# A change to a kernel

A Trainium2 kernel in raw Bass. Each change is traced through the code before it is run; then its result is given, and at the end why.

## The inputs

From the reference program:

~~~python
D_MODEL = 1024
BATCH = 1
SEQ = 256
DEPTH = 1
NORM_EPS = 1e-6
GDN_HEADS = 4
GDN_HEAD_DIM = 128
GDN_WIDTH = GDN_HEADS * GDN_HEAD_DIM
GDN_CONV = 4
GDN_CHUNK = 64
NSA_HEADS = 8
NSA_KV_GROUPS = 2
NSA_GROUP_HEADS = NSA_HEADS // NSA_KV_GROUPS
NSA_HEAD_DIM = 64
NSA_WIDTH = NSA_HEADS * NSA_HEAD_DIM
NSA_KV_WIDTH = NSA_KV_GROUPS * NSA_HEAD_DIM
CMP_BLOCK = 32
CMP_STRIDE = 16
CMP_HIDDEN = 128
SEL_BLOCK = 64
SEL_COUNT = 16
WINDOW = 512
Q_BLOCK = 128
ROPE_THETA = 500000.0
ROPE_DIM = NSA_HEAD_DIM // 4
FORCED_SCORE = 1000.0
NEG_INF = -1e30
FFN_HIDDEN = -(-8 * D_MODEL // (3 * 256)) * 256
IN_SIZES = (3 * GDN_WIDTH, GDN_WIDTH, GDN_HEADS, GDN_HEADS,
            NSA_WIDTH, NSA_KV_WIDTH, NSA_KV_WIDTH, NSA_KV_WIDTH, NSA_KV_WIDTH, NSA_KV_WIDTH, NSA_KV_WIDTH,
            3 * NSA_HEADS, D_MODEL, D_MODEL)
IN_WIDTH = 4 * GDN_WIDTH + 2 * GDN_HEADS + NSA_WIDTH + 6 * NSA_KV_WIDTH + 3 * NSA_HEADS + 2 * D_MODEL
D_MIX = D_MODEL
HEAD_DIM = 64
TOP_K = 2
def setup_inputs(seed=0):
    out = dict(first_inputs(seed))
    for name, value in second_inputs(seed + 1).items():
        if name != "x":
            out[name + "_2"] = value
    return out
def setup_inputs(seed=0):
    import zlib
    import numpy as np
    out = dict(_drawn_inputs(seed))
    spreads = {}
    factors = {'cmp_pos_k': 8.0,
     'cmp_pos_v': 5.399,
     'f_b_in_2': 2.828,
     'f_freq_2': 3.152,
     'norm2_g_2': 3.166,
     'b_group_2': 5.32,
     'b_router_2': 6.145,
     'final_g_2': 2.954}
    for name, (base, spread) in spreads.items():
        noise = np.random.default_rng([zlib.crc32(name.encode()), seed]).standard_normal(out[name].shape)
        drawn = base * np.exp(spread * noise) if base else spread * noise
        out[name] = jnp.asarray(drawn.astype(out[name].dtype))
    for name, factor in factors.items():
        out[name] = (out[name] * factor).astype(out[name].dtype)
    return out
~~~

## The kernel

This version passes the check below. Parts that the changes do not touch are left out, as marked.

~~~python
from contextlib import ExitStack
import concourse.bass as bass
from concourse import mybir
F32 = mybir.dt.float32
I32 = mybir.dt.int32
ALU = mybir.AluOpType
ACT = mybir.ActivationFunctionType
AX_X = mybir.AxisListType.X
P = 128
T = 256
NB = T // P
D = 1024
KT = D // P
# ... lines 14 to 28 left out
N_FC = FFN // FC
DH2 = 512
NHT = DH2 // P
# ... lines 32 to 38 stand in the diff
BANK = 512
TWO_PI = 6.283185307179586
ROUND_MAGIC = 12582912.0
# ... lines 42 to 56 left out
C_ONE = C_POS + 2 * CMP_A
# ... lines 58 to 63 left out
R_BIAS = R_FIN2 + D
R_IOTA = R_BIAS + N_GRP + N_EXP
R_BIG = R_IOTA + 64
N_ROWS = R_BIG + N_EXP
# ... lines 68 to 92 left out
def since(stage, n):
    return PLACE.get(stage, (stage, 0))[1] + n
# ... lines 95 to 102 left out
def spread(ap, axis, n):
    ap = ap.unsqueeze(axis)
    shape = list(ap.shape)
    shape[axis] = n
    return ap.broadcast_to(shape)
def two_layer_program(nc, dram, dump=None):
    with ExitStack() as ctx:
        sig = Signals(nc, ctx)
        def sb(name, *shape, dt=F32):
            return ctx.enter_context(nc.sbuf_tensor("sb_" + name, [P, *shape], dt))[:]
        ps = ctx.enter_context(nc.psum_tensor("ps", [P, 8, BANK], F32))[:]
        ring = sb("ring", SLOTS, 4096)
        squares = sb("squares", N_SQ, P)
        cols = sb("cols", N_COLS)
        rows = sb("rows", N_ROWS)
        x = sb("x", NB, D)
        hT = sb("hT", KT, T)
        stat = sb("stat", 16)
        own = sb("own", 6, 1024)
        raw = sb("raw", CT, T + TAPS - 1)
        silu_z = sb("silu_z", NB, 512)
        nsa = sb("nsa", NB, N_HEADS64, NSA_D)
        merge = sb("merge", NB, 2, D)
# ... lines 126 to 129 left out
        raw_flat = raw.rearrange("p c t -> p (c t)")
# ... lines 131 to 180 left out
        gatedT = ctx.enter_context(nc.sbuf_tensor("sb_gatedT", [P, 2, NB, FC // P, P], F32))[:]
# ... lines 182 to 192 left out
        nsa_flat = nsa.rearrange("p b h d -> p (b h d)")
        gatedT_flat = gatedT.rearrange("p i b f n -> p (i b f n)")
# ... lines 195 to 202 left out
        m_unit = [merge_flat[:, n * 1024:(n + 1) * 1024] for n in range(4)]
# ... lines 204 to 214 left out
        root_hy, root_fo = m_unit[3], gatedT_flat
        route = lambda n, w: raw_flat[:, n:n + w].rearrange("p (b e) -> p b e", b=NB)
        logits = route(0, 72)
        l_grp, l_exp = logits[:, :, 0:N_GRP], logits[:, :, N_GRP:]
        eq4, one_grp, eq, one1, one2, chosen = route(72, 8), route(80, 8), route(88, 64), route(152, 64), route(216, 64), route(280, 64)
        best = route(344, 2)
        ex = route(352, 10)
        shift, slot_of = route(368, 64), route(432, 64)
        vec = lambda n, w: raw_flat[:, n:n + w]
        over_ends = [vec(500, N_EXP), vec(532, N_EXP)]
        more, counts, base = vec(564, N_EXP), vec(596, N_EXP), vec(628, N_EXP)
        steps = vec(660, 7 * N_EXP).rearrange("p (e m) -> p e m", m=7)
        table_cmp = vec(900, 16 * N_EXP).rearrange("p (i e) -> p i e", e=N_EXP)
        table = vec(1420, 17)
# ... lines 229 to 234 stand in the diff
        down_part = own[:, 2, :]
        hgT = own[:, 1, 0:256].rearrange("p (k c) -> p k c", c=CAP)
        pick = [own[:, 3, 512 + 64 * n:576 + 64 * n].rearrange("p (b c) -> p b c", b=NB) for n in range(2)]
        pick_tmp = [own[:, 3, 640 + 32 * n:672 + 32 * n] for n in range(3 * NB)]
        zero = own[:, 3, 832:960]
        pick4 = [own[:, 4, 256 * n:256 * (n + 1)].rearrange("p (b j c) -> p b j c", b=NB, j=4) for n in range(2)]
        pickT = own[:, 4, 512:768].rearrange("p (b t) -> p b t", b=NB)
# ... lines 242 to 248 stand in the diff
            def gather(par):
                for b in range(NB):
                    for j in range(4):
                        m = pe.matmul(ps[group(j), 0, 0:256], pick[par][:, b, :], xn[:, b, j * 256:(j + 1) * 256],
                                      start=(b == 0), stop=(b == NB - 1))
                return m
            def turn(bank, part):
                for c in range(2):
                    m = pe.transpose(ps[:, bank, c * P:(c + 1) * P], part[:, c * P:(c + 1) * P], ident)
# ... lines 258 to 268 stand in the diff
                turn(3, gu_part)
                for b in range(NB):
                    m = pe.transpose(ps[:, 3, 256 + b * P:256 + (b + 1) * P], pick4[par][:, b].rearrange("p j c -> p (j c)"), ident)
                return m
            def down(slot):
                w = ring[:, slot, :].rearrange("p (f n) -> p f n", n=D)
                for half in range(2):
                    for j in range(4):
# ... lines 277 to 287 stand in the diff
            iota = rows[:, R_IOTA:R_IOTA + CAP]
            for b in range(NB):
                hit, hit_w, other_w = pick_tmp[3 * b:3 * b + 3]
                dve.tensor_scalar(hit, iota, slots_of[:, b:b + 1], None, ALU.is_equal)
                link(dve.tensor_scalar(hit_w, iota, slots_of[:, b:b + 1], weights[:, b:b + 1], ALU.is_equal, ALU.mult))
                at = NB + b
                dve.scalar_tensor_tensor(pick[par][:, b, :], iota, slots_of[:, at:at + 1], hit, ALU.is_equal, ALU.add)
                link(dve.tensor_scalar(other_w, iota, slots_of[:, at:at + 1], weights[:, at:at + 1], ALU.is_equal, ALU.mult))
                link(dve.tensor_tensor(hit_w, hit_w, other_w, ALU.add))
                dve.tensor_copy(pick4[par][:, b], spread(hit_w, 1, 4))
            return dve.tensor_scalar(slots_of, slots_of, -float(CAP), None, ALU.add)
# ... lines 299 to 301 left out
        def chain(eng, name):
            count = [0]
            def link(ins):
                count[0] += 1
                ins.then_inc(sig(name), 1)
                eng.wait_ge(sig(name), count[0])
# ... lines 308 to 310 left out
        def arrived(eng, what):
            slot, use = where[what]
            eng.wait_ge(sig(f"slot{slot}_loaded"), 16 * use)
# ... lines 314 to 320 left out
        def _(sp):
            for b in range(NB):
                sp.dma_start(x[:, b, :], dram["x"][:, b, :]).then_inc(sig(f"x{b}_loaded"), 16)
            sp.dma_start(squares, dram["squares"]).then_inc(sig("const_loaded"), 16)
            sp.dma_start(cols, dram["cols"]).then_inc(sig("const_loaded"), 16)
            for n, what in enumerate(stream):
                slot, use = where[what]
# ... lines 328 to 331 left out
                if kind == "w_in" and i == 6:
                    dst = dst.rearrange("p (k n) -> p k n", n=BANK)[:, :, 0:288]
                    src = dram["w_in"][i][:, :, 0:288]
                elif kind == "w_in":
                    src = dram["w_in"][i].rearrange("p k n -> p (k n)")
                elif kind == "cmp":
                    src = dram["cmp_w1"].rearrange("p v a n -> p (v a n)")
                elif kind == "branch":
                    src = dram["w_branch"][i].rearrange("p k n -> p (k n)")
                else:
                    src = dram["w_out"][i].rearrange("p k n -> p (k n)")
                sp.dma_start(dst, src).then_inc(sig(f"slot{slot}_loaded"), 16)
                if n == 1:
                    sp.dma_start(rows, dram["rows"]).then_inc(sig("rows_loaded"), 16)
                    sp.dma_start(rope, dram["rope"]).then_inc(sig("nsa_const_loaded"), 16)
                    sp.dma_start(vis, dram["vis"]).then_inc(sig("nsa_const_loaded"), 16)
                    sp.dma_start(cmp_w2, dram["cmp_w2"]).then_inc(sig("nsa_const_loaded"), 16)
                    sp.dma_start(emb, dram["emb"]).then_inc(sig("filter_small_loaded"), 16)
                    sp.dma_start(filt_in, dram["filt_in"]).then_inc(sig("filter_small_loaded"), 16)
                    sp.dma_start(filt_mid, dram["filt_mid"].rearrange("p a n -> p (a n)")).then_inc(sig("filter_small_loaded"), 16)
                    sp.dma_start(w_route, dram["w_route"]).then_inc(sig("mix_const_loaded"), 16)
            sp.wait_ge(sig("o_made"), N_CHUNK)
            for name, dst in (("dft_fwd", own[:, 0, :]), ("dft_bwd", own[:, 1, :]), ("decay", own[:, 4, :])):
                sp.dma_start(dst, dram[name].rearrange("p a n -> p (a n)")).then_inc(sig("filter_loaded"), 16)
            sp.dma_start(filt_out, dram["filt_out"]).then_inc(sig("filter_loaded"), 16)
            wait_used(sp, ("branch", 0))
            def load_gate_up(s):
                sp.dma_start(ring[:, s.par, :], dram["w_gu"][s.n].rearrange("p k h n -> p (k h n)"))\
                  .then_inc(sig(f"gu{s.par}_loaded"), 16)
            def load_down(s):
                sp.dma_start(ring[:, 2, s.par * 2048:(s.par + 1) * 2048], dram["w_dn"][s.n].rearrange("p f n -> p (f n)"))\
                  .then_inc(sig(f"dn{s.par}_loaded"), 16)
            load_gate_up(Step(0))
            wait_used(sp, ("branch", 1))
            for name, dst in (("dft_inv", own[:, 2, :]), ("dft_time", own[:, 3, :])):
                sp.dma_start(dst, dram[name].rearrange("p a n -> p (a n)")).then_inc(sig("mix_const_loaded"), 16)
# ... lines 368 to 387 left out
            for c, slot in enumerate(IN2_SLOTS):
                if c == 3:
                    sp.wait_ge(sig("gu_made"), 2 * (N_FC - 1))
                sp.dma_start(ring[:, slot, :], dram["w_in2"][c].rearrange("p k n -> p (k n)")).then_inc(sig(f"slot{slot}_loaded"), 16)
# ... lines 392 to 414 stand in the diff
            with sp.If(n_over > 0):
                with sp.Fori(0, n_over) as i:
                    sp.wait_ge(sig("over_next"), i + 1)
                    expert = sp.value_load(table_i[0:1, bass.ds(i, 1)], min_val=0, max_val=N_EXP - 1)
# ... lines 419 to 427 stand in the diff
            pool.wait_ge(sig("const_loaded"), 32)
            for t in (inv, invT):
                pool.tensor_copy(t.rearrange("p b h n -> p (b h) n"), spread(ident, 1, NB * H_GDN)).then_inc(sig("inverse_started"), 1)
# ... lines 431 to 434 left out
        def _(pe):
            def transposes(bank, sources, signal):
                for n, s in enumerate(sources):
                    m = pe.transpose(ps[:, bank, n * P:(n + 1) * P], s, ident)
                m.then_inc(sig(signal), 1)
            def turn_rows(tok, ready, signal, first_free=None):
# ... lines 441 to 705 left out
            for ct in range(NHT):
                for n in range(4):
                    b, d = n // 2, n % 2
                    one = C_ONE + (1 if (b, d) == (0, 1) else 0)
# ... lines 710 to 718 left out
            def gate_up(s, first=False):
                pe.wait_ge(sig(f"gu{s.par}_loaded"), 16 * s.turns)
                w = ring[:, s.par, :].rearrange("p (k n) -> p k n", n=BANK)
                if not first:
                    pe.wait_ge(sig("gatedT_ready"), s.n - 1)
                for b in range(NB):
                    if first:
                        pe.wait_ge(sig("h2_ready"), since("h2_ready", 4))
                    for k in range(KT):
                        m = pe.matmul(ps[:, 2 * s.par + b, :], hT[:, k, b * P:(b + 1) * P], w[:, k, :],
                                      start=(k == 0), stop=(k == KT - 1))
                    m.then_inc(sig("gu_made"), 1)
# ... lines 731 to 776 left out
            def project_hyena(n):
                pr = HYENA_PAIRS[n]
                slot = IN2_SLOTS[pr // 2]
# ... lines 780 to 834 left out
            pe.wait_ge(sig("prod_ready"), since("prod_ready", 1))
# ... lines 836 to 847 left out
            pe.wait_ge(sig("hy_normed"), since("hy_normed", 1))
            project_mixed(every, range(0, 2), y_hy, False, False)
            pe.wait_ge(sig("hy_normed"), since("hy_normed", 2))
            for b in range(NB):
                project_mixed([(b, 0), (b, 1)], range(2, 4), y_hy, False, True).then_inc(sig("out2_made"), 1)
# ... lines 853 to 857 left out
            n = N_GRP + N_EXP
            for b in range(NB):
                pe.wait_ge(sig("h4_ready"), since("h4_ready", 2 * b + 2))
                for k in range(KT):
                    m = pe.matmul(ps[:, 4, b * n:(b + 1) * n], hT[:, k, b * P:(b + 1) * P], w_route[:, k, :], start=(k == 0), stop=(k == KT - 1))
# ... lines 863 to 869 left out
            gather, turn_item_rows, item_gate_up, turn_gate_up, item_down, scatter = item_steps(pe)
            pe.wait_ge(sig("zero_ready"), since("zero_ready", 1))
# ... lines 872 to 885 stand in the diff
                pe.wait_ge(sig("gu_part_ready"), n + 1)
                turn_gate_up(par).then_inc(sig("gate_up_turned"), 1)
                if not last:
                    pe.wait_ge(sig("rows_part_ready"), n + 2)
                    turn_item_rows(1 - par).then_inc(sig("item_rows_turned"), 1)
                pe.wait_ge(sig("act_ready"), n + 1)
# ... lines 892 to 907 stand in the diff
                with pe.Fori(0, n_over) as i:
                    pe.wait_ge(sig("over_vector"), 6 * i + 1)
                    gather(0).then_inc(sig("over_tensor"), 1)
                    pe.wait_ge(sig("over_vector"), 6 * i + 2)
# ... lines 912 to 918 stand in the diff
                    item_down(ITEM_SLOTS[0][2]).then_inc(sig("over_tensor"), 1)
                    pe.wait_ge(sig("over_vector"), 6 * i + 6)
                    scatter(True, True).then_inc(sig("over_tensor"), 1)
        @block.scalar
        def _(act):
            link = chain(act, "act_chain")
            def root(values, ready, n, done):
                act.wait_ge(sig(ready), since(ready, n))
                act.activation(values, values, ACT.Sqrt).then_inc(sig(done), 1)
            root(stat[:, 0:NB], "row_mean", 1, "row_root")
            act.wait_ge(sig("raw_padded"), 1)
            for pr in range(6):
                act.wait_ge(sig("qkv_projected"), pr + 1)
                act.activation(raw[:, 2 * pr:2 * pr + 2, TAPS - 1:], ps[:, 4 + pr % 4, :].rearrange("p (c t) -> p c t", t=T),
                               ACT.Copy).then_inc(sig("qkv_out"), 1)
# ... lines 934 to 936 left out
            for b in range(NB):
                columns_out(b, silu_z[:, b, :], ACT.Silu).then_inc(sig("projected_out"), 1)
# ... lines 939 to 944 left out
            for b in range(NB):
                columns_out(4 + b, flat[:, b, 512:1024], ACT.Copy).then_inc(sig("projected_out"), 1)
            for b in range(NB):
# ... lines 948 to 950 left out
                act.activation(ctl[:, b, 28:32], ps[:, 2 + b, 284:288], ACT.Copy).then_inc(sig("projected_out"), 1)
# ... lines 952 to 955 left out
            act.activation(small[:, 64:68], rows[:, R_ALOG:R_ALOG + 4], ACT.Exp).then_inc(sig("softplus_ready"), 1)
# ... lines 957 to 960 left out
            def merge_gates(first, end):
                for n in range(first, end):
                    branch, half, b = (n - 8) // 4, (n - 8) // 2 % 2, n % 2
                    columns_out(n, merge[:, b, branch, half * BANK:(half + 1) * BANK], ACT.Sigmoid).then_inc(sig("projected_out"), 1)
# ... lines 965 to 1067 left out
            for src, ready, total in ((x[:, 0, :], 1, 0), (merge[:, 0, 0, :], 2, 4), (x[:, 1, :], 3, 1)):
# ... lines 1069 to 1071 left out
                act.activation(hT_flat[:, 0:1024], src, ACT.Square, accum_out=stat[:, total:total + 1]).then_inc(sig("x3_squared"), 1)
# ... lines 1073 to 1075 left out
            act.activation(kernF.rearrange("p f n -> p (f n)"), ps[:, 0:4, :].rearrange("p f n -> p (f n)"), ACT.Copy).then_inc(sig("kernF_ready"), 1)
            for b in range(NB):
                act.activation(x[:, b, :], merge[:, b, 0, :], ACT.Copy, scale=stat[:, b:b + 1]).then_inc(sig("x3_ready"), 1)
            act.wait_ge(sig("u2_padded"), 1)
            def hyena_out(n):
                pr = HYENA_PAIRS[n]
                act.wait_ge(sig("u2_projected"), n + 1)
                act.activation(u2[:, 2 * pr:2 * pr + 2, 1:T + 1], ps[:, 4 + n % 4, :].rearrange("p (c t) -> p c t", t=T),
                               ACT.Copy).then_inc(sig("u2_out"), 1)
            for b in range(NB):
                act.wait_ge(sig("four_projected"), since("four_projected", b + 1))
                act.activation(u_four[:, b, :], ps[:, b, :], ACT.Copy).then_inc(sig("four_ready"), 1)
            hyena_out(0)
            hyena_out(1)
            for ct in range(NHT):
                act.wait_ge(sig("four1_made"), since("four1_made", ct + 1))
                act.activation(four1[:, ct, :], ps[:, ct, :], ACT.Copy).then_inc(sig("four1_ready"), 1)
# ... lines 1093 to 1095 left out
            act.activation(y_fo, ps[:, 0:2, :].rearrange("p b (c t) -> p (b c) t", t=T), ACT.Copy).then_inc(sig("y_fo_ready"), 1)
# ... lines 1097 to 1102 left out
            for b in range(NB):
                act.wait_ge(sig("z_turned"), since("z_turned", b + 1))
                act.activation(z_tok[:, b, :], ps[:, 6 + b, :], ACT.Copy).then_inc(sig("z_tok_ready"), 1)
            for f in range(4):
                act.wait_ge(sig("zF_made"), since("zF_made", f + 1))
                act.activation(zF[:, f, :], ps[:, f, :], ACT.Copy).then_inc(sig("zF_ready"), 1)
# ... lines 1109 to 1111 left out
                part = root_hy[:, n * BANK:(n + 1) * BANK]
                act.wait_ge(sig("hy_mean"), since("hy_mean", n + 1))
                act.activation(part, part, ACT.Sqrt).then_inc(sig("hy_root"), 1)
# ... lines 1115 to 1120 stand in the diff
                act.wait_ge(sig("gathered"), n + 1)
                act.activation(rows_part, ps[:, 0, 0:256], ACT.Copy).then_inc(sig("rows_part_ready"), 1)
            def item_out(n, last=False):
                act.wait_ge(sig("item_gu_made"), n + 1)
                act.activation(gu_part, ps[:, 2, 0:256], ACT.Copy).then_inc(sig("gu_part_ready"), 1)
                if not last:
# ... lines 1127 to 1129 left out
                act.wait_ge(sig("item_down_made"), n + 1)
                act.activation(down_part[:, 0:BANK], ps[:, 1, :], ACT.Copy).then_inc(sig("down_scalar"), 1)
            rows_part_out(0)
            with act.Fori(0, N_EXP - 1) as n:
                item_out(n)
            item_out(N_EXP - 1, last=True)
            act.wait_ge(sig("table_ready"), since("table_ready", 1))
            n_over = act.value_load(table_i[0:1, 16:17], min_val=0, max_val=16)
            with act.If(n_over > 0):
                with act.Fori(0, n_over) as i:
                    act.wait_ge(sig("over_tensor"), 6 * i + 4)
# ... lines 1141 to 1143 left out
        def _(dve):
            link = chain(dve, "dve_chain")
            rows_scaled = [0]
            def row_scales(src, junk, ready=None):
                for b in range(NB):
                    if ready:
                        dve.wait_ge(sig(ready[b][0]), ready[b][1])
                    link(dve.tensor_tensor_reduce(junk, src[:, b, :], src[:, b, :], 1.0, 0.0, ALU.mult, ALU.add, stat[:, b:b + 1]))
                dve.tensor_scalar(stat[:, 0:NB], stat[:, 0:NB], 1.0 / D, EPS, ALU.mult, ALU.add).then_inc(sig("row_mean"), 1)
                rows_scaled[0] += 1
                dve.wait_ge(sig("row_root"), rows_scaled[0])
                link(dve.reciprocal(stat[:, 0:NB], stat[:, 0:NB]))
# ... lines 1156 to 1164 left out
            for b in range(NB):
                dve.tensor_scalar(merge[:, b, 0, :], x[:, b, :], stat[:, b:b + 1], None, ALU.mult).then_inc(sig("x_normed"), 1)
# ... lines 1167 to 1169 left out
            for k in range(TAPS):
                for ct in range(CT):
                    tap = cols[:, C_CONV + k * CT + ct:C_CONV + k * CT + ct + 1]
                    src = raw[:, ct, k:k + T]
# ... lines 1174 to 1348 left out
            for c in range(N_CHUNK):
# ... lines 1350 to 1358 left out
                if c < N_CHUNK - 1:
# ... lines 1360 to 1362 left out
                    for h in range(H_GDN):
# ... lines 1364 to 1366 left out
                        else:
                            last = exp_gc[:, b, h, r.stop - 1:r.stop]
# ... lines 1369 to 1436 left out
            root1, root2, scale = stat[:, 0:NB], stat[:, 4:4 + NB], stat[:, 8:8 + NB]
# ... lines 1438 to 1489 left out
            dve.tensor_tensor(prodF[:, im, :], prodF[:, im, :], cross, ALU.add).then_inc(sig("prod_ready"), 1)
# ... lines 1491 to 1500 left out
            for n in range(2):
                dve.wait_ge(sig("hy_root"), since("hy_root", n + 1))
                head_norms(y_hy[:, 2 * n:2 * n + 2], root_hy[:, n * BANK:(n + 1) * BANK], C_MIXG + 2 * n).then_inc(sig("hy_normed"), 1)
            dve.wait_ge(sig("x3_ready"), NB)
            for b in range(NB):
                dve.wait_ge(sig("out2_made"), since("out2_made", b + 1))
# ... lines 1507 to 1513 stand in the diff
                wide = lambda v: v.broadcast_to([P, NB, n])
                link(dve.tensor_reduce(best, values, AX_X, ALU.max))
                link(dve.tensor_tensor(tmp, values, wide(best), ALU.is_equal))
                link(dve.tensor_tensor(tmp, tmp, big, ALU.mult))
                link(dve.tensor_reduce(first, tmp, AX_X, ALU.min))
                link(dve.tensor_tensor(out, big, wide(first), ALU.is_equal))
            dve.wait_ge(sig("logits_made"), since("logits_made", 1))
            n = N_GRP + N_EXP
            for b in range(NB):
                ins = dve.scalar_tensor_tensor(logits[:, b, :], ps[:, 4, b * n:(b + 1) * n], stat[:, b:b + 1], rows[:, R_BIAS:R_BIAS + n],
# ... lines 1524 to 1526 left out
            link(dve.tensor_tensor(ex[:, :, 0:N_GRP], l_grp, best.broadcast_to([P, NB, N_GRP]), ALU.subtract))
            in_group = lambda b: spread(one_grp[:, b, :], 2, EPG)
            by_group = lambda v, b: v[:, b, :].rearrange("p (g e) -> p g e", e=EPG)
            link(dve.tensor_scalar(eq4, one_grp, -1.0, -NEG, ALU.add, ALU.mult))
            for b in range(NB):
                link(dve.tensor_tensor(by_group(l_exp, b), by_group(l_exp, b), in_group(b), ALU.mult))
                link(dve.tensor_tensor(by_group(l_exp, b), by_group(l_exp, b), spread(eq4[:, b, :], 2, EPG), ALU.add))
            first_best(l_exp, N_EXP, eq, one1)
            link(dve.tensor_copy(second, best))
            link(dve.scalar_tensor_tensor(l_exp, one1, 2 * NEG, l_exp, ALU.mult, ALU.add))
# ... lines 1537 to 1545 stand in the diff
            w1 = weights[:, 0:NB].rearrange("p (b e) -> p b e", e=1)
# ... lines 1547 to 1580 stand in the diff
            def activation_out():
                return dve.tensor_tensor(actT.rearrange("p (h c) s -> p c h s", h=2),
                                         silu_g.rearrange("p (c h s) -> p c h s", c=2, h=2), by_tile(ps[:, 3, 0:256])[:, :, 2:4, :], ALU.mult)
# ... lines 1584 to 1588 left out
            def item_vector(par, n, picks=True, last=False):
# ... lines 1590 to 1592 left out
                if not last:
                    item_rows_out(n + 1)
                dve.wait_ge(sig("item_down_made"), n + 1)
# ... lines 1596 to 1606 left out
                    dve.wait_ge(sig("pick_chain"), self.n)
            pick_link = Links()
            item_picks(dve, pick_link, 0).then_inc(sig("picked"), 1)
# ... lines 1610 to 1626 stand in the diff
            with dve.If(n_over > 0):
                with dve.Fori(0, n_over) as i:
                    over_link.n = i * PICK_LINKS + N_EXP * PICK_LINKS
                    item_picks(dve, over_link, 0).then_inc(sig("over_vector"), 1)
                    dve.wait_ge(sig("over_tensor"), 6 * i + 1)
                    dve.tensor_copy(rows_part, ps[:, 0, 0:256]).then_inc(sig("over_vector"), 1)
                    dve.wait_ge(sig("over_tensor"), 6 * i + 2)
                    rows_out().then_inc(sig("over_vector"), 1)
                    dve.wait_ge(sig("over_tensor"), 6 * i + 3)
# ... lines 1636 to 1639 left out
                    dve.wait_ge(sig("over_tensor"), 6 * i + 5)
                    dve.tensor_copy(down_part, halves(1)).then_inc(sig("over_vector"), 1)
                    dve.wait_ge(sig("over_tensor"), 6 * i + 6)
# ... lines 1643 to 1647 left out
            for b in range(NB):
                dve.scalar_tensor_tensor(merge[:, b, 0, :], x[:, b, :], stat[:, b:b + 1], rows[:, R_FIN2:R_FIN2 + D], ALU.mult, ALU.mult)\
                   .then_inc(sig("out_ready"), 1)
# ... lines 1651 to 1700 left out
    add = np.where(vis > 0, 0, NEG)
# ... lines 1702 to 1704 left out
def _layout(np, x):
    f = lambda n: np.asarray(x[n], np.float32)
    feat = lambda v: v.reshape(-1, P).T
    tiles = lambda w: w.reshape(w.shape[0] // P, P, w.shape[1]).transpose(1, 0, 2)
# ... lines 1709 to 1729 left out
    to = np.arange(2 * n_blocks)[None]
    add = ((i[:, None] // 64 == to // n_blocks) & (i[:, None] % 32 == to % n_blocks)).astype(np.float32)
    pos = [f(n)[0].reshape(CMP_A, P).T for n in ("cmp_pos_k", "cmp_pos_v")]
    one = np.ones((P, 2), np.float32)
    one[0, 1] = 0
# ... lines 1735 to 1753 left out
def kernel(**inputs):
# ... lines 1755 to 1759 left out
    dram = {k: nc.dram_tensor(k, a.shape, F32, kind="ExternalInput").ap() for k, a in arrays.items()}
    dram["out"] = nc.dram_tensor("out", (P, NB, D), F32, kind="ExternalOutput").ap()
# ... lines 1762 to 1764 left out
~~~

## The check

Each version is built for the chip and then run in the instruction-level simulator with its race detector on. The run must end, and the outputs must be finite and agree with the reference within bounds. A version can fail by a data race, a semaphore race, a deadlock, NaN or inf, wrong values, a read of memory that it has not written, or a refusal by the build. The simulator fills memory that was never written with NaN and refuses most reads of bytes that still belong to an earlier tile.

## Change 1, to the kernel above

~~~diff
--- before.py
+++ after.py
@@ -32,7 +32,7 @@
 N_EXP, N_GRP, EPG = 32, 4, 8
 DE = 512
 CAP = 32
-MAX_ITEMS = 2 * T // CAP + N_EXP
+FAR = 65536.0
 EPS = 1e-6
 NEG = -1e30
 SLOTS = 6
@@ -229,6 +229,8 @@
         first, second = vec(1440, NB).rearrange("p (b e) -> p b e", e=1), vec(1442, NB).rearrange("p (b e) -> p b e", e=1)
         slots_of = vec(1444, 2 * NB)
         weights = vec(1448, 2 * NB)
+        slots_beyond = vec(1452, 2 * NB)
+        rank_count = vec(1456, 96)
         table_i = sb("table_i", 17, dt=I32)
         xn = merge[:, :, 0, :]
         rows_part, gu_part = (own[:, 0, n * 256:(n + 1) * 256] for n in range(2))
@@ -242,7 +244,14 @@
         silu_g = own[:, 4, 768:896]
         actT = own[:, 4, 896:1024].rearrange("p (f c) -> p f c", c=CAP)
         by_tile = lambda turned: turned.rearrange("p (c j s) -> p c j s", c=2, j=4)
-        ITEM_SLOTS = ((3, 4, 5), (1, 0, 2))
+        ITEM_SLOTS = ((4, 5, 3), (1, 0, 2))
+        FIRST_SLOTS = (3, 4, 5)
+        SPARE_ITEM = 2
+        SPARE = ([nsa_flat[:, k * DE:(k + 1) * DE] for k in range(5)] + [raw_flat[:, 1556 + k * DE:1556 + (k + 1) * DE] for k in range(3)],
+                 [m_unit[1][:, 0:DE], m_unit[1][:, DE:], m_unit[3][:, 0:DE], m_unit[3][:, DE:], gatedT_flat[:, 0:DE], gatedT_flat[:, DE:],
+                  silu_z[:, 0, :], silu_z[:, 1, :]])
+        def gate_up_tiles(slots):
+            return [[ring[:, slot, k * DE:(k + 1) * DE] for k in range(KT)] for slot in slots[0:2]]
         def item_steps(pe):
             def group(j):
                 return slice(CAP * j, CAP * (j + 1))
@@ -258,11 +267,10 @@
                 return m
             def turn_rows(par):
                 return turn(1, rows_part)
-            def gate_up(par, slots):
-                w = [ring[:, slots[n], :].rearrange("p (k n) -> p k n", n=DE) for n in range(2)]
+            def gate_up(w):
                 for k in range(KT):
                     for j in range(4):
-                        m = pe.matmul(ps[group(j), 2, 0:256], hgT[:, k, :], w[j // 2][:, k, (j % 2) * 256:(j % 2 + 1) * 256],
+                        m = pe.matmul(ps[group(j), 2, 0:256], hgT[:, k, :], w[j // 2][k][:, (j % 2) * 256:(j % 2 + 1) * 256],
                                       start=(k == 0), stop=(k == KT - 1))
                 return m
             def turn_gate_up(par):
@@ -277,11 +285,13 @@
                         m = pe.matmul(ps[group(j), 1 + half, :], actT[:, j, :], w[:, j, half * BANK:(half + 1) * BANK],
                                       start=True, stop=True)
                 return m
-            def scatter(start, stop):
+            def scatter(start, stop, signal=None):
                 for b in range(NB):
                     for half in range(2):
                         m = pe.matmul(ps[:, 4 + 2 * b + half, :], pickT[:, b, :], down_part[:, half * BANK:(half + 1) * BANK],
                                       start=start, stop=stop, skip_group_check=True)
+                    if signal:
+                        m.then_inc(sig(signal), 1)
                 return m
             return gather, turn_rows, gate_up, turn_gate_up, down, scatter
         def item_picks(dve, link, par):
@@ -392,23 +402,44 @@
             for half, slot in enumerate(OUT2_SLOTS):
                 sp.wait_ge(sig("gu_made" if half == 0 else "down_made"), 2 * N_FC if half == 0 else N_FC)
                 sp.dma_start(ring[:, slot, :], dram["w_out2"][half].rearrange("p k n -> p (k n)")).then_inc(sig(f"slot{slot}_loaded"), 16)
-            def load_item(par, expert, done=None, first=False):
-                for n, slot in enumerate(ITEM_SLOTS[par]):
-                    if first and n == 1:
-                        sp.wait_ge(sig("out2_made"), since("out2_made", 2))
-                    if done is not None and n == 0:
-                        sp.wait_ge(sig("item_gu_made"), done)
-                    if done is not None and n == 2:
-                        sp.wait_ge(sig("item_down_made"), done)
-                    src = dram["w_exp"][expert].rearrange("p i n -> p (i n)")[:, n * 4096:(n + 1) * 4096] if isinstance(expert, int) \
-                        else dram["w_exp"][bass.ds(expert, 1)].rearrange("e p i n -> p (e i n)")[:, n * 4096:(n + 1) * 4096]
-                    sp.dma_start(ring[:, slot, :], src).then_inc(sig(f"item{par}_{n}_loaded"), 16)
+            def load_part(par, expert, n, slot):
+                src = dram["w_exp"][expert].rearrange("p i n -> p (i n)")[:, n * 4096:(n + 1) * 4096] if isinstance(expert, int) \
+                    else dram["w_exp"][bass.ds(expert, 1)].rearrange("e p i n -> p (e i n)")[:, n * 4096:(n + 1) * 4096]
+                sp.dma_start(ring[:, slot, :], src).then_inc(sig(f"item{par}_{n}_loaded"), 16)
+            def load_item(par, expert, parts=range(3)):
+                for n in parts:
+                    if n == 0:
+                        sp.wait_ge(sig("item_gu_made"), expert - 1)
+                    if n == 2:
+                        sp.wait_ge(sig("item_down_made"), expert - 1)
+                    load_part(par, expert, n, ITEM_SLOTS[par][n])
+            def load_spare(n, first, end, to):
+                src = dram["w_exp"][SPARE_ITEM].rearrange("p i n -> p (i n)")[:, n * 4096 + first * DE:n * 4096 + end * DE]
+                sp.dma_start(to, src).then_inc(sig("spare_loaded"), 16)
             sp.wait_ge(sig("u2_projected"), 6)
-            load_item(0, 0)
-            load_item(1, 1, first=True)
-            with sp.Fori(0, N_EXP // 2 - 1) as i:
-                for par in range(2):
-                    load_item(par, 2 * i + par + 2, 2 * i + par + 1)
+            for n, slot in enumerate(FIRST_SLOTS):
+                load_part(0, 0, n, slot)
+            load_part(1, 1, 0, ITEM_SLOTS[1][0])
+            sp.wait_ge(sig("prod_ready"), since("prod_ready", 1))
+            load_spare(0, 0, 5, nsa_flat[:, 0:5 * DE])
+            load_spare(0, 5, 8, raw_flat[:, 1556:1556 + 3 * DE])
+            load_spare(1, 4, 6, gatedT_flat)
+            sp.wait_ge(sig("hy_normed"), since("hy_normed", 2))
+            load_spare(1, 0, 2, m_unit[1])
+            load_spare(1, 2, 4, m_unit[3])
+            sp.wait_ge(sig("out2_made"), since("out2_made", 2))
+            load_part(1, 1, 1, ITEM_SLOTS[1][1])
+            load_part(1, 1, 2, ITEM_SLOTS[1][2])
+            load_spare(1, 6, 8, silu_z.rearrange("p b n -> p (b n)"))
+            sp.wait_ge(sig("item_gu_made"), 1)
+            load_part(0, SPARE_ITEM, 2, ITEM_SLOTS[0][2])
+            load_part(0, 4, 0, ITEM_SLOTS[0][0])
+            load_item(1, 3)
+            load_item(0, 4, (1, 2))
+            with sp.Fori(0, (N_EXP - 6) // 2) as i:
+                for k in range(2):
+                    load_item(1 - k, 2 * i + 5 + k)
+            load_item(1, N_EXP - 1)
             sp.wait_ge(sig("table_ready"), since("table_ready", 1))
             sp.wait_ge(sig("item_down_made"), N_EXP)
             n_over = sp.value_load(table_i[0:1, 16:17], min_val=0, max_val=16)
@@ -419,9 +450,10 @@
                     for n, slot in enumerate(ITEM_SLOTS[0]):
                         sp.dma_start(ring[:, slot, :], dram["w_exp"][bass.ds(expert, 1)].rearrange("e p i n -> p (e i n)")[:, n * 4096:(n + 1) * 4096])\
                           .then_inc(sig("over_loaded"), 16)
-            sp.wait_ge(sig("out_ready"), NB)
-            sp.dma_start(dram["out"], merge[:, :, 0, :]).then_inc(sig("out_stored"), 16)
-            sp.wait_ge(sig("out_stored"), 16)
+            for b in range(NB):
+                sp.wait_ge(sig("out_ready"), b + 1)
+                sp.dma_start(dram["out"][:, b, :], merge[:, b, 0, :]).then_inc(sig("out_stored"), 16)
+            sp.wait_ge(sig("out_stored"), 16 * NB)
         @block.gpsimd
         def _(pool):
             pool.memset(raw[:, :, 0:TAPS - 1], 0.0).then_inc(sig("raw_padded"), 1)
@@ -872,14 +904,15 @@
             for bank in range(4, 8):
                 pe.matmul(ps[:, bank, :], zero, squares[:, 0:4, :].rearrange("p a n -> p (a n)"), start=True, stop=False, skip_group_check=True)
             pe.wait_ge(sig("picked"), 1)
+            pe.wait_ge(sig("xn_ready"), NB)
             gather(0).then_inc(sig("gathered"), 1)
             pe.wait_ge(sig("rows_part_ready"), 1)
             turn_item_rows(0).then_inc(sig("item_rows_turned"), 1)
-            def item(par, n, turn, last=False):
+            def item(par, n, tiles, gu_loaded, down_slot, turn, last=False):
                 pe.wait_ge(sig("hg_ready"), n + 1)
-                for k in range(2):
-                    pe.wait_ge(sig(f"item{par}_{k}_loaded"), 16 * turn)
-                item_gate_up(par, ITEM_SLOTS[par]).then_inc(sig("item_gu_made"), 1)
+                for name, count in gu_loaded:
+                    pe.wait_ge(sig(name), count)
+                item_gate_up(tiles).then_inc(sig("item_gu_made"), 1)
                 if not last:
                     pe.wait_ge(sig("picked"), n + 2)
                     gather(1 - par).then_inc(sig("gathered"), 1)
@@ -892,16 +925,24 @@
                 if not last:
                     pe.wait_ge(sig("hg_ready"), n + 2)
                 pe.wait_ge(sig(f"item{par}_2_loaded"), 16 * turn)
-                item_down(ITEM_SLOTS[par][2]).then_inc(sig("item_down_made"), 1)
+                item_down(down_slot).then_inc(sig("item_down_made"), 1)
                 pe.wait_ge(sig("pickT_ready"), n + 1)
                 pe.wait_ge(sig("down_scalar"), n + 1)
                 pe.wait_ge(sig("down_vector"), n + 1)
-                scatter(False, last).then_inc(sig("scattered"), 1)
-            with pe.Fori(0, N_EXP // 2 - 1) as i:
+                scatter(False, last, "scattered")
+            def ring_item(par, n, half, last=False):
+                turn = half if par == 0 else half + 1
+                item(par, n, gate_up_tiles(ITEM_SLOTS[par]), [(f"item{par}_{k}_loaded", 16 * turn) for k in range(2)],
+                     ITEM_SLOTS[par][2], half + 1, last)
+            item(0, 0, gate_up_tiles(FIRST_SLOTS), [("item0_0_loaded", 16), ("item0_1_loaded", 16)], FIRST_SLOTS[2], 1)
+            ring_item(1, 1, 0)
+            item(0, SPARE_ITEM, SPARE, [("spare_loaded", 96)], ITEM_SLOTS[0][2], 2)
+            ring_item(1, 3, 1)
+            with pe.Fori(0, N_EXP // 2 - 3) as i:
                 for par in range(2):
-                    item(par, 2 * i + par, i + 1)
-            item(0, N_EXP - 2, N_EXP // 2)
-            item(1, N_EXP - 1, N_EXP // 2, last=True)
+                    ring_item(par, 2 * i + 4 + par, i + 2)
+            ring_item(0, N_EXP - 2, N_EXP // 2 - 1)
+            ring_item(1, N_EXP - 1, N_EXP // 2 - 1, last=True)
             pe.wait_ge(sig("table_ready"), since("table_ready", 1))
             n_over = pe.value_load(table_i[0:1, 16:17], min_val=0, max_val=16)
             with pe.If(n_over > 0):
@@ -912,7 +953,7 @@
                     turn_item_rows(0).then_inc(sig("over_tensor"), 1)
                     pe.wait_ge(sig("over_vector"), 6 * i + 3)
                     pe.wait_ge(sig("over_loaded"), 48 * i + 48)
-                    item_gate_up(0, ITEM_SLOTS[0]).then_inc(sig("over_tensor"), 1)
+                    item_gate_up(gate_up_tiles(ITEM_SLOTS[0])).then_inc(sig("over_tensor"), 1)
                     pe.wait_ge(sig("over_vector"), 6 * i + 4)
                     turn_gate_up(0).then_inc(sig("over_tensor"), 1)
                     pe.wait_ge(sig("over_vector"), 6 * i + 5)
@@ -1115,6 +1156,8 @@
             root(stat[:, 0:NB], "row_mean", 5, "row_root")
             act.wait_ge(sig("ex_ready"), since("ex_ready", 1))
             act.activation(ex, ex, ACT.Exp).then_inc(sig("ex_out"), 1)
+            for b in range(NB):
+                act.activation(xn[:, b, :], x[:, b, :], ACT.Copy, scale=stat[:, b:b + 1]).then_inc(sig("xn_ready"), 1)
             def silu_gate():
                 return act.activation(silu_g.rearrange("p (c h s) -> p c h s", c=2, h=2), by_tile(ps[:, 3, 0:256])[:, :, 0:2, :], ACT.Silu)
             def rows_part_out(n):
@@ -1507,7 +1550,7 @@
                 dve.tensor_tensor(x[:, b, :], x[:, b, :], halves(4 + 2 * b), ALU.add).then_inc(sig("x4_summed"), 1)
             dve.wait_ge(sig("x4_summed"), NB)
             turned_out(0, "x4_turned", "h4_ready", C_N2)
-            row_scales(x, merge[:, 0, 1, :])
+            row_scales(x, own[:, 5, :])
             dve.memset(zero, 0.0).then_inc(sig("zero_ready"), 1)
             def first_best(values, n, tmp, out):
                 big = spread(rows[:, R_BIG:R_BIG + n], 1, NB)
@@ -1537,9 +1580,6 @@
             first_best(l_exp, N_EXP, eq, one2)
             dve.tensor_tensor(chosen, one1, one2, ALU.add).then_inc(sig("chosen_ready"), 1)
             dve.tensor_tensor(ex[:, :, N_GRP:N_GRP + 1], best, second, ALU.subtract).then_inc(sig("ex_ready"), 1)
-            for b in range(NB):
-                ins = dve.tensor_scalar(xn[:, b, :], x[:, b, :], stat[:, b:b + 1], None, ALU.mult)
-            link(ins)
             dve.wait_ge(sig("ex_out"), 1)
             link(dve.tensor_reduce(best, ex[:, :, 0:N_GRP], AX_X, ALU.add))
             link(dve.scalar_tensor_tensor(first, ex[:, :, N_GRP:N_GRP + 1], 1.0, best, ALU.add, ALU.mult))
@@ -1547,34 +1587,41 @@
             w2 = weights[:, NB:2 * NB].rearrange("p (b e) -> p b e", e=1)
             link(dve.reciprocal(w1, first))
             link(dve.tensor_tensor(w2, w1, ex[:, :, N_GRP:N_GRP + 1], ALU.mult))
+            iota = rows[:, R_IOTA:R_IOTA + N_EXP]
+            link(dve.tensor_scalar(base, iota, float(CAP), None, ALU.mult))
             dve.wait_ge(sig("ranks_made"), since("ranks_made", 1))
-            link(dve.tensor_scalar(counts, ps[:, 3, 64:96], 1.0 / CAP, None, ALU.mult))
-            link(dve.tensor_tensor(steps, spread(counts, 2, 7), spread(rows[:, R_IOTA + 1:R_IOTA + 8], 1, N_EXP), ALU.is_gt))
-            link(dve.tensor_reduce(more, steps, AX_X, ALU.add))
-            link(dve.tensor_copy(over_ends[0], more))
-            for k in range(5):
-                a, b, s = over_ends[k % 2], over_ends[(k + 1) % 2], 1 << k
-                dve.tensor_copy(b[:, 0:s], a[:, 0:s])
-                link(dve.tensor_tensor(b[:, s:], a[:, s:], a[:, 0:N_EXP - s], ALU.add))
-            ends = over_ends[1]
-            iota = rows[:, R_IOTA:R_IOTA + N_EXP]
-            link(dve.tensor_tensor(base, ends, more, ALU.subtract))
-            link(dve.tensor_tensor(base, base, iota, ALU.subtract))
-            link(dve.tensor_scalar(base, base, float(CAP), float(CAP * (N_EXP - 1)), ALU.mult, ALU.add))
-            rank = ps[:, 3, 0:64].rearrange("p (b e) -> p b e", b=NB)
-            link(dve.tensor_scalar(shift, rank, float(CAP), None, ALU.is_ge))
-            link(dve.tensor_tensor(shift, shift, spread(base, 1, NB), ALU.mult))
-            link(dve.tensor_tensor(slot_of, rank, shift, ALU.add))
-            link(dve.tensor_scalar(base, iota, float(CAP), None, ALU.mult))
-            link(dve.tensor_tensor(slot_of, slot_of, spread(base, 1, NB), ALU.add))
-            for n, one in enumerate((one1, one2)):
-                link(dve.tensor_tensor(eq, one, slot_of, ALU.mult))
-                link(dve.tensor_reduce(slots_of[:, n * NB:(n + 1) * NB], eq, AX_X, ALU.add))
-            link(dve.tensor_tensor(table_cmp, spread(ends, 1, 16), spread(rows[:, R_IOTA:R_IOTA + 16], 2, N_EXP), ALU.is_le))
-            link(dve.tensor_reduce(table[:, 0:16], table_cmp, AX_X, ALU.add))
-            link(dve.tensor_scalar(table[:, 0:16], table[:, 0:16], float(N_EXP - 1), None, ALU.min))
-            link(dve.tensor_copy(table[:, 16:17], ends[:, N_EXP - 1:N_EXP]))
-            dve.tensor_copy(table_i, table).then_inc(sig("table_ready"), 1)
+            link(dve.tensor_copy(rank_count, ps[:, 3, 0:96]))
+            rank = rank_count[:, 0:64].rearrange("p (b e) -> p b e", b=NB)
+            link(dve.tensor_scalar(shift, rank, float(CAP), FAR, ALU.is_ge, ALU.mult))
+            link(dve.tensor_tensor(slot_of, rank, spread(base, 1, NB), ALU.add))
+            link(dve.tensor_tensor(shift, shift, slot_of, ALU.add))
+            def places(source, out):
+                for n, one in enumerate((one1, one2)):
+                    link(dve.tensor_tensor(eq, one, source, ALU.mult))
+                    link(dve.tensor_reduce(out[:, n * NB:(n + 1) * NB], eq, AX_X, ALU.add))
+            places(shift, slots_of)
+            def places_beyond():
+                link(dve.tensor_scalar(counts, rank_count[:, 64:96], 1.0 / CAP, None, ALU.mult))
+                link(dve.tensor_tensor(steps, spread(counts, 2, 7), spread(rows[:, R_IOTA + 1:R_IOTA + 8], 1, N_EXP), ALU.is_gt))
+                link(dve.tensor_reduce(more, steps, AX_X, ALU.add))
+                link(dve.tensor_copy(over_ends[0], more))
+                for k in range(5):
+                    a, b, s = over_ends[k % 2], over_ends[(k + 1) % 2], 1 << k
+                    dve.tensor_copy(b[:, 0:s], a[:, 0:s])
+                    link(dve.tensor_tensor(b[:, s:], a[:, s:], a[:, 0:N_EXP - s], ALU.add))
+                ends = over_ends[1]
+                link(dve.tensor_tensor(base, ends, more, ALU.subtract))
+                link(dve.tensor_tensor(base, base, iota, ALU.subtract))
+                link(dve.tensor_scalar(base, base, float(CAP), float(CAP * (N_EXP - 1)), ALU.mult, ALU.add))
+                link(dve.tensor_scalar(shift, rank, float(CAP), None, ALU.is_ge))
+                link(dve.tensor_tensor(shift, shift, spread(base, 1, NB), ALU.mult))
+                link(dve.scalar_tensor_tensor(slot_of, slot_of, -float(CAP * N_EXP), shift, ALU.add, ALU.add))
+                places(slot_of, slots_beyond)
+                link(dve.tensor_tensor(table_cmp, spread(ends, 1, 16), spread(rows[:, R_IOTA:R_IOTA + 16], 2, N_EXP), ALU.is_le))
+                link(dve.tensor_reduce(table[:, 0:16], table_cmp, AX_X, ALU.add))
+                link(dve.tensor_scalar(table[:, 0:16], table[:, 0:16], float(N_EXP - 1), None, ALU.min))
+                link(dve.tensor_copy(table[:, 16:17], ends[:, N_EXP - 1:N_EXP]))
+                dve.tensor_copy(table_i, table).then_inc(sig("table_ready"), 1)
             def rows_out():
                 return dve.tensor_tensor(hgT.rearrange("p (j c) s -> p c j s", j=4), by_tile(ps[:, 1, 0:256]),
                                          spread(cols[:, C_N2:C_N2 + KT].rearrange("p (j c) -> p c j", j=4), 3, CAP), ALU.mult)
@@ -1610,17 +1657,19 @@
             dve.wait_ge(sig("picked"), 1)
             item_picks(dve, pick_link, 1).then_inc(sig("picked"), 1)
             item_rows_out(0)
+            places_beyond()
             with dve.Fori(0, N_EXP // 2 - 1) as i:
                 pick_link.n = i * (2 * PICK_LINKS) + 2 * PICK_LINKS
                 for par in range(2):
                     item_vector(par, 2 * i + par)
             item_vector(0, N_EXP - 2, picks=False)
             item_vector(1, N_EXP - 1, picks=False, last=True)
-            dve.wait_ge(sig("scattered"), N_EXP)
-            for b in range(NB):
+            for b in range(NB):
+                dve.wait_ge(sig("scattered"), NB * (N_EXP - 1) + b + 1)
                 ins = dve.tensor_tensor(x[:, b, :], x[:, b, :], halves(4 + 2 * b), ALU.add)
             link(ins)
             dve.wait_ge(sig("picked"), N_EXP)
+            link(dve.tensor_copy(slots_of, slots_beyond))
             dve.sem_inc(sig("over_next"), 1)
             n_over = dve.value_load(table_i[0:1, 16:17], min_val=0, max_val=16)
             over_link = Links()
~~~

### Trace

1. The diff, in order.
- Constants: MAX_ITEMS is replaced by FAR.
- raw_flat: `slots_beyond` takes 1452–1455 and `rank_count` takes 1456–1551.
- ITEM_SLOTS[0] becomes (4,5,3), FIRST_SLOTS is (3,4,5), and SPARE tiles lie in nsa, raw, merge units 1 and 3, gatedT and silu_z.
- `gate_up` takes a list of tiles, and `scatter` may signal once per b.
- SP: the item loads are rewritten over `item{par}_{n}_loaded` and `spare_loaded`, and the output is stored per b.
- PE: waits `xn_ready`; items 0–3 are peeled.
- ACT writes xn in place of DVE; the norm's junk goes to own[:,5].
- DVE: overflow places move into `places_beyond`, which runs after the first picks; the final x sum waits per b; slots_of is reloaded from slots_beyond.

2. Space inside raw_flat. raw holds 12·259 = 3108 columns if CT is 12, as six pairs in ACT's loop imply. rank_count ends at 1552; the spare takes 1556 to 3092. No overlap with the routing fields, and no overrun.

3. The spare tiles. Part 0 has five nsa tiles (2560 columns, matching NB·20·64) and three raw tiles, eight in all. Part 1 is m_unit[1] for k 0–1, m_unit[3] for k 2–3, gatedT for k 4–5 and silu_z for k 6–7, and the loads use the same k ranges. Six DMAs give 96, which is the value PE waits for, so any completion order is fine. xn is units 0 and 2, disjoint from 1 and 3. Whether nsa, raw and gatedT are dead at `prod_ready`, and own[:,5] at the norm, rests on left-out lines.

4. Slot arithmetic. Main pass: rank ≥ 32 gives 65536 + slot, which after 32 subtractions of 32 still misses iota 0–31. Beyond: base is 32(ends − more − e) + 992; adding rank + 32e − 1024 gives rank − 32 + 32(ends − more), the overflow position. For rank < 32 the value is below zero and never matches. The values agree with the old scheme after N_EXP subtractions.

5. Does `places_beyond` disturb live data? It writes base, shift, slot_of, eq and the tables, each after a linked reader, and never slots_of. The ranks come from `rank_count`, copied out and linked before `picked`, so PE's later transposes into bank 3 meet no pending read. The table is now made later, but every user waits `table_ready` or, on DVE, comes after many linked operations. Closed.

6. xn on ACT. `scale=stat[:, b:b+1]` was written by the linked reciprocal, and x was summed earlier; ACT has waited `ex_ready`, issued by DVE after both. PE's `pe.wait_ge(sig("xn_ready"), NB)` precedes the first gather. A later DVE write of stat or x follows `scattered`, which follows that gather. Closed.

7. `scattered` now rises twice per item: 31 items give 62, and the last gives 63 and 64. DVE waits 62+b+1, so b=0 reads banks 4–5 while PE may write banks 6–7. Different banks do not collide, as the Trainium skill's PSUM page states. Any user of `scattered` in left-out lines is not visible.

8. Load counts on PE. Item 0 waits 16 on item0_0, item0_1 and item0_2. Item 1 waits 16 on item1. Item 2 waits spare 96 and item0_2 ≥ 32. Item 3 waits item1 ≥ 32. Item 4 (half 2) waits item0_0 and item0_1 ≥ 32 and item0_2 ≥ 48. Item 30 (half 15): item0_0 ≥ 240, item0_2 ≥ 256. SP's loads on item0_0 are items 0, 4, 6, …, 30, which is 15; on item0_2 there is one more. Item 31 waits 256 on item1, from 16 loads. SP's loop has 13 trips, items 5 to 30, then 31. The totals match, so no count is short.

9. Slot reuse. Slot 3 (item 0 part 0) and slot 4 (item 0 part 1) are reloaded after `item_gu_made` ≥ 1. Slot 5 (item 0's down weights) is reloaded by `load_item(0, 4, (1, 2))` only after the `item_down_made` ≥ 2 wait of `load_item(1, 3)`. Slot 3's next reload waits item_down_made ≥ 3. Item 6 waits gu ≥ 5. Bytes are protected throughout.

10. Does each semaphore also protect its increments? For item0_0 the second load, `load_part(0, 4, 0, …)`, follows item_gu_made ≥ 1, which PE raised after waiting item0_0 ≥ 16. Good. item0_1's second load comes after item_down_made ≥ 2. Good. item1's second loads come after gu ≥ 2 and down ≥ 2. Good.

11. item0_2: the first load is item 0 part 2 into slot 5. The second is `load_part(0, SPARE_ITEM, 2, ITEM_SLOTS[0][2])`, preceded only by `sp.wait_ge(sig("item_gu_made"), 1)`. What did PE observe before raising that? For item 0: `hg_ready`, item0_0 ≥ 16 and item0_1 ≥ 16. PE's `pe.wait_ge(sig(f"item{par}_2_loaded"), 16 * turn)`, turn 1, comes later, after gather, turn_gate_up and the act waits. Nothing between requires the slot 5 DMA to have finished.

12. Is there another order? SP's waits in between are prod_ready, hy_normed, out2_made and item_gu_made; none follows from item0_2. Both DMAs are issued by SP, but the Trainium skill's DMA page states that completion is not FIFO per issuing engine, and that two DMAs in flight sharing one semaphore can satisfy the lower wait with the later one's increments. So the ≥ 16 wait for slot 5 can be met partly by slot 3's load. The removed code guarded this: part 2 waited `item_down_made`, raised after the earlier part 2 had been waited for. Here the second increment and PE's first wait are unordered on every schedule, even if the first load usually lands long before.

13. Remaining: the output store sums two DMAs to 32, each after its `out_ready` count. Clean.

14. Values, counts and slots hold. The weak point is item0_2_loaded, raised by a second DMA before anyone has waited for the first; the detector should report an increment not ordered with a wait. Reuse of nsa, raw, gatedT or own[:,5] could give a data race in unprinted lines, but no printed line shows it. The forecast is a semaphore race, with a pass possible if the detector judges only the simulated timing.

Verdict before the run: it fails with a semaphore race (chance of passing: 17 in 100).

### Result

The version failed with a semaphore race.

~~~text
SemaphoreRace: PE (I-1885) waits for semaphore $130 item0_2_loaded >= 16, which can be met by SP (I-171) (incremented it to 16) and also by SP (I-185) (incremented it to 32): on hardware the wait may pass after either.
~~~

## Trying a fix

Steps 11 and 12 found it: PE (I-1885) is item 0's wait for `item0_2_loaded` >= 16, SP (I-171) its own load, SP (I-185) the `SPARE_ITEM` load, raising to 32. The second load must follow the first's increments; waiting for those on SP keeps the early prefetch.

~~~diff
--- before.py
+++ after.py
@@ -433,4 +433,5 @@
             load_spare(1, 6, 8, silu_z.rearrange("p b n -> p (b n)"))
             sp.wait_ge(sig("item_gu_made"), 1)
+            sp.wait_ge(sig("item0_2_loaded"), 16)
             load_part(0, SPARE_ITEM, 2, ITEM_SLOTS[0][2])
             load_part(0, 4, 0, ITEM_SLOTS[0][0])
~~~

The increments to 32 now come after those to 16, so PE's lower wait cannot be met by a mixture, although PE has not yet waited. The first load depends on nothing after this point, so no deadlock arises, and all counts stay. Later reloads follow PE's earlier waits. The remaining risk is a data race that this message hid, likely in the reuse of nsa, raw, gatedT or own[:,5], whose last readers are partly left out. Chance of passing: 83 in 100.

The patched version passed the check.

The pass confirms that SP's wait for 16 removes the reported race, and the data race the forecast feared, a guess at left-out lines, did not show; the patched version was not run on a chip. The patch cures the fault and keeps the prefetch; SP's later issues now also stand behind that wait. An order after PE's wait for 16 would also do, since that wait would then pass only after those increments. No printed line shows another place to mend.

## Why change 1 failed

The rule is in the message and in the Trainium skill's DMA page: two DMAs in flight sharing one semaphore can fill a lower count before the first has landed. The old `load_item` waited `item_down_made` before refilling part 2, and PE raised that only after its wait on the earlier load. By that page a chip could let PE read slot 5 before all its weights landed, though the first load's long lead makes it unlikely.

The trace in hindsight. The forecast was right. Steps 11 and 12 decided it, with the pair and the missing order the message gives.

Step 9's slot order holds, but it protects only the bytes: the load into slot 3 is safe after `item_gu_made` >= 1, while its increment of `item0_2_loaded` is not.

The pass of the patched version, with the spare buffers unchanged, settles for the checker the doubts of steps 3 and 7 that rested on left-out lines.

To carry over. When a prefetch is moved earlier onto a semaphore already used by another DMA, check that the count SP waits for before it is raised by the consumer after its wait for the previous load on that same semaphore, not merely after its waits on sibling parts. Failing that, the new load can be ordered after the previous load's full count, as by a wait on SP, or be given a semaphore of its own.
